# Rounding of the last conformer activation group moved from the Vector engine to the Scalar engine

A Trainium2 kernel in raw Bass, reviewed for correctness before it was run.

## The reference

~~~python
import math
import jax, jax.numpy as jnp
from jax import lax
import numpy as np
D_MODEL = 2048
BATCH = 1
SEQ = 256
DEPTH = 1
DEC_BATCH = 8
DEC_SEQ = 8
PAST_LEN = 2048
PAGE_SIZE = 128
D_MIX = 2 * D_MODEL
D_SSM = D_MIX // 2
D_CONV = D_MIX - D_SSM
SSD_HEAD_DIM = 64
SSD_HEADS = D_SSM // SSD_HEAD_DIM
SSD_GROUPS = 4
SSD_REP = SSD_HEADS // SSD_GROUPS
SSD_STATE = 128
SSD_CONV_W = 4
SSD_CHUNK = 128
D_XBC = D_SSM + 2 * SSD_GROUPS * SSD_STATE
CONF_CONV_W = 31
D_FF = 4 * D_MODEL
Z_END = D_SSM
XBC_END = Z_END + D_XBC
DT_END = XBC_END + SSD_HEADS
N_IN = DT_END + 2 * D_CONV
EPS = 1e-6
kernel_name = "hymba_ssd_conformer_sandwich_decoder_step"
def rmsnorm(x, w):
    xf = x.astype(jnp.float32)
    r = lax.rsqrt(jnp.mean(xf * xf, axis=-1, keepdims=True) + EPS)
    return (xf * r).astype(x.dtype) * w
def layernorm(x, w, b):
    xf = x.astype(jnp.float32)
    mu = jnp.mean(xf, axis=-1, keepdims=True)
    var = jnp.mean(jnp.square(xf - mu), axis=-1, keepdims=True)
    return ((xf - mu) * lax.rsqrt(var + EPS)).astype(x.dtype) * w + b
def causal_depthwise_conv(u, buf, w, b):
    ext = jnp.concatenate([buf.astype(u.dtype), u], axis=1)
    ch = u.shape[-1]
    out = lax.conv_general_dilated(ext, w[:, None, :].astype(u.dtype), window_strides=(1,), padding='VALID',
                                   dimension_numbers=('NWC', 'WIO', 'NWC'), feature_group_count=ch)
    new_buf = ext[:, -(w.shape[0] - 1):]
    return out + b, new_buf
def ssd_scan(x, dt, A, B, C, h0):
    b, l = x.shape[:2]
    q = min(SSD_CHUNK, l)
    nc = -(-l // q)
    pad = nc * q - l
    if pad:
        padf = lambda a: jnp.pad(a, [(0, 0), (0, pad)] + [(0, 0)] * (a.ndim - 2))
        x, dt, B, C = padf(x), padf(dt), padf(B), padf(C)
    x = x.reshape(b, nc, q, *x.shape[2:])
    dt = dt.reshape(b, nc, q, *dt.shape[2:])
    B = B.reshape(b, nc, q, *B.shape[2:])
    C = C.reshape(b, nc, q, *C.shape[2:])
    cum = jnp.cumsum(dt * A, axis=2)
    causal = jnp.tril(jnp.ones((q, q), dtype=bool))[None, None, :, :, None, None]
    seg = cum[:, :, :, None] - cum[:, :, None, :]
    Lmat = jnp.exp(jnp.where(causal, seg, -jnp.inf))
    CB = jnp.einsum('bcign,bcjgn->bcijg', C, B)
    W = CB[..., None] * Lmat * dt[:, :, None]
    y_diag = jnp.einsum('bcijgr,bcjgrp->bcigrp', W, x)
    decay_to_end = jnp.exp(cum[:, :, -1:] - cum)
    chunk_states = jnp.einsum('bcjgn,bcjgr,bcjgrp->bcgrpn', B, decay_to_end * dt, x)
    chunk_decay = jnp.exp(cum[:, :, -1])
    def step(h, inp):
        d, s = inp
        return d[..., None, None] * h + s, h
    h_final, h_starts = lax.scan(step, h0, (jnp.moveaxis(chunk_decay, 1, 0), jnp.moveaxis(chunk_states, 1, 0)))
    h_starts = jnp.moveaxis(h_starts, 0, 1)
    y_off = jnp.einsum('bcign,bcgrpn->bcigrp', C, h_starts) * jnp.exp(cum)[..., None]
    y = (y_diag + y_off).reshape(b, nc * q, *x.shape[3:])[:, :l]
    return y, h_final
def mixer(u, h0, ssd_buf, conf_buf, w_in, ssd_conv_w, ssd_conv_b, dt_bias, a_log, d_skip, ssd_norm_w,
          conf_conv_w, conf_conv_b, conf_norm_w, conf_norm_b, w_out):
    b, l, _ = u.shape
    dtype = u.dtype
    proj = u @ w_in
    z = proj[..., :Z_END]
    xbc = proj[..., Z_END:XBC_END]
    dt_raw = proj[..., XBC_END:DT_END]
    glu = proj[..., DT_END:]
    xbc_c, new_ssd_buf = causal_depthwise_conv(xbc, ssd_buf, ssd_conv_w, ssd_conv_b)
    xbc_c = jax.nn.silu(xbc_c)
    xs = xbc_c[..., :D_SSM]
    Bm = xbc_c[..., D_SSM:D_SSM + SSD_GROUPS * SSD_STATE]
    Cm = xbc_c[..., D_SSM + SSD_GROUPS * SSD_STATE:]
    dt = jax.nn.softplus(dt_raw.astype(jnp.float32) + dt_bias.astype(jnp.float32))
    A = -jnp.exp(a_log.astype(jnp.float32))
    x5 = xs.astype(jnp.float32).reshape(b, l, SSD_GROUPS, SSD_REP, SSD_HEAD_DIM)
    y, h_new = ssd_scan(x5, dt.reshape(b, l, SSD_GROUPS, SSD_REP), A.reshape(SSD_GROUPS, SSD_REP),
                        Bm.astype(jnp.float32).reshape(b, l, SSD_GROUPS, SSD_STATE),
                        Cm.astype(jnp.float32).reshape(b, l, SSD_GROUPS, SSD_STATE),
                        h0.astype(jnp.float32).reshape(b, SSD_GROUPS, SSD_REP, SSD_HEAD_DIM, SSD_STATE))
    y = y + d_skip.astype(jnp.float32).reshape(SSD_GROUPS, SSD_REP)[..., None] * x5
    g = y.reshape(b, l, D_SSM) * jax.nn.silu(z.astype(jnp.float32))
    g = g.reshape(b, l, SSD_GROUPS, D_SSM // SSD_GROUPS)
    g = g * lax.rsqrt(jnp.mean(g * g, axis=-1, keepdims=True) + EPS)
    ssd_out = g.reshape(b, l, D_SSM).astype(dtype) * ssd_norm_w
    v = glu[..., :D_CONV] * jax.nn.sigmoid(glu[..., D_CONV:])
    vc, new_conf_buf = causal_depthwise_conv(v, conf_buf, conf_conv_w, conf_conv_b)
    conf_out = jax.nn.silu(layernorm(vc, conf_norm_w, conf_norm_b))
    mix = jnp.concatenate([ssd_out, conf_out], axis=-1) @ w_out
    h_new = h_new.reshape(b, SSD_HEADS, SSD_HEAD_DIM, SSD_STATE).astype(dtype)
    return mix, h_new, new_ssd_buf, new_conf_buf
def trunk(x, st_ssm, st_ssd_conv, st_conf, w_in, ssd_conv_w, ssd_conv_b, dt_bias, a_log, d_skip, ssd_norm_w,
          conf_conv_w, conf_conv_b, conf_norm_w, conf_norm_b, w_out, norm_pre_mix, norm_post_mix,
          norm_pre_mlp, norm_post_mlp, w_up, w_down):
    new_ssm, new_sc, new_cc = [], [], []
    for i in range(DEPTH):
        mix, h_new, sbuf, cbuf = mixer(rmsnorm(x, norm_pre_mix[i]), st_ssm[i], st_ssd_conv[i], st_conf[i],
                                       w_in[i], ssd_conv_w[i], ssd_conv_b[i], dt_bias[i], a_log[i], d_skip[i],
                                       ssd_norm_w[i], conf_conv_w[i], conf_conv_b[i], conf_norm_w[i],
                                       conf_norm_b[i], w_out[i])
        x = x + rmsnorm(mix, norm_post_mix[i])
        hid = jnp.square(jax.nn.relu(rmsnorm(x, norm_pre_mlp[i]) @ w_up[i]))
        x = x + rmsnorm(hid @ w_down[i], norm_post_mlp[i])
        new_ssm.append(h_new)
        new_sc.append(sbuf)
        new_cc.append(cbuf)
    return x, jnp.stack(new_ssm), jnp.stack(new_sc), jnp.stack(new_cc)
def setup_inputs(seed: int = 0) -> dict:
    key = jax.random.key(seed)
    ks = jax.random.split(key, 24)
    nrm = lambda k, s, sc: jax.random.normal(k, s, jnp.float32) * sc
    dt0 = jnp.exp(jax.random.uniform(ks[8], (DEPTH, SSD_HEADS), jnp.float32) * (math.log(0.1) - math.log(0.001)) + math.log(0.001))
    dt_bias = dt0 + jnp.log(-jnp.expm1(-dt0))
    a_log = jnp.log(jax.random.uniform(ks[9], (DEPTH, SSD_HEADS), jnp.float32, 1.0, 16.0))
    return {
        "x_prompt": nrm(ks[0], (BATCH, SEQ, D_MODEL), 1.0),
        "x_sample": nrm(ks[1], (DEC_BATCH, DEC_SEQ, D_MODEL), 1.0),
        "state_ssm": nrm(ks[2], (DEPTH, DEC_BATCH, SSD_HEADS, SSD_HEAD_DIM, SSD_STATE), 0.3),
        "state_ssd_conv": nrm(ks[3], (DEPTH, DEC_BATCH, SSD_CONV_W - 1, D_XBC), 1.0),
        "state_conformer_conv": nrm(ks[4], (DEPTH, DEC_BATCH, CONF_CONV_W - 1, D_CONV), 0.5),
        "w_in": nrm(ks[5], (DEPTH, D_MODEL, N_IN), D_MODEL ** -0.5),
        "ssd_conv_w": nrm(ks[6], (DEPTH, SSD_CONV_W, D_XBC), SSD_CONV_W ** -0.5),
        "ssd_conv_b": nrm(ks[7], (DEPTH, D_XBC), 0.02),
        "dt_bias": dt_bias,
        "a_log": a_log,
        "d_skip": 1.0 + nrm(ks[10], (DEPTH, SSD_HEADS), 0.1),
        "ssd_norm_w": 1.0 + nrm(ks[11], (DEPTH, D_SSM), 0.05),
        "conf_conv_w": nrm(ks[12], (DEPTH, CONF_CONV_W, D_CONV), CONF_CONV_W ** -0.5),
        "conf_conv_b": nrm(ks[13], (DEPTH, D_CONV), 0.02),
        "conf_norm_w": 1.0 + nrm(ks[14], (DEPTH, D_CONV), 0.05),
        "conf_norm_b": nrm(ks[15], (DEPTH, D_CONV), 0.02),
        "w_out": nrm(ks[16], (DEPTH, D_MIX, D_MODEL), D_MIX ** -0.5),
        "norm_pre_mix": 1.0 + nrm(ks[17], (DEPTH, D_MODEL), 0.05),
        "norm_post_mix": 1.0 + nrm(ks[18], (DEPTH, D_MODEL), 0.05),
        "norm_pre_mlp": 1.0 + nrm(ks[19], (DEPTH, D_MODEL), 0.05),
        "norm_post_mlp": 1.0 + nrm(ks[20], (DEPTH, D_MODEL), 0.05),
        "w_up": nrm(ks[21], (DEPTH, D_MODEL, D_FF), D_MODEL ** -0.5),
        "w_down": nrm(ks[22], (DEPTH, D_FF, D_MODEL), D_FF ** -0.5),
    }
def reference(x_prompt, x_sample, state_ssm, state_ssd_conv, state_conformer_conv, w_in, ssd_conv_w, ssd_conv_b,
              dt_bias, a_log, d_skip, ssd_norm_w, conf_conv_w, conf_conv_b, conf_norm_w, conf_norm_b, w_out,
              norm_pre_mix, norm_post_mix, norm_pre_mlp, norm_post_mlp, w_up, w_down):
    weights = (w_in, ssd_conv_w, ssd_conv_b, dt_bias, a_log, d_skip, ssd_norm_w, conf_conv_w, conf_conv_b,
               conf_norm_w, conf_norm_b, w_out, norm_pre_mix, norm_post_mix, norm_pre_mlp, norm_post_mlp,
               w_up, w_down)
    dt_p = x_prompt.dtype
    b = x_prompt.shape[0]
    zero_ssm = jnp.zeros((DEPTH, b, SSD_HEADS, SSD_HEAD_DIM, SSD_STATE), dt_p)
    zero_sc = jnp.zeros((DEPTH, b, SSD_CONV_W - 1, D_XBC), dt_p)
    zero_cc = jnp.zeros((DEPTH, b, CONF_CONV_W - 1, D_CONV), dt_p)
    y_prompt, p_ssm, p_sc, p_cc = trunk(x_prompt, zero_ssm, zero_sc, zero_cc, *weights)
    y_sample, s_ssm, s_sc, s_cc = trunk(x_sample, state_ssm, state_ssd_conv, state_conformer_conv, *weights)
    return (y_prompt, y_sample, p_ssm, p_sc, p_cc, s_ssm, s_sc, s_cc)
_drawn_inputs = setup_inputs
def setup_inputs(seed=0):
    import zlib
    import numpy as np
    out = dict(_drawn_inputs(seed))
    spreads = {}
    factors = {'conf_conv_b': 3.335, 'conf_norm_b': 6.93}
    for name, (base, spread) in spreads.items():
        noise = np.random.default_rng([zlib.crc32(name.encode()), seed]).standard_normal(out[name].shape)
        drawn = base * np.exp(spread * noise) if base else spread * noise
        out[name] = __import__('jax').numpy.asarray(drawn.astype(out[name].dtype))
    for name, factor in factors.items():
        out[name] = (out[name] * factor).astype(out[name].dtype)
    return out
~~~

## The kernel before

This version passed the check below.

Parts that the change does not touch are left out, as marked.

~~~python
from contextlib import ExitStack
import numpy as np
import concourse.bass as bass
from concourse import mybir
F32 = mybir.dt.float32
F32R = mybir.dt.float32r
BF16 = mybir.dt.bfloat16
ALU = mybir.AluOpType
ACT = mybir.ActivationFunctionType
ds = bass.ds
P = 128
D = 2048
NT = D // P
SEQ = 256
NB, DS = 8, 8
TOK = SEQ + NB * DS
HEADS, HD, GROUPS, STATE = 32, 64, 4, 128
D_XBC = D + 2 * GROUPS * STATE
NX = D_XBC // P
TAPS, XTAPS = 31, 4
HALO, XHALO = TAPS - 1, XTAPS - 1
D_FF = 4 * D
COL_Z, COL_XBC, COL_DT, COL_GLU = 0, D, D + D_XBC, D + D_XBC + HEADS
EPS = 1e-6
PEXT = HALO + SEQ
SEXT = HALO + DS
VLEN = PEXT + NB * SEXT
XPEXT = XHALO + SEQ
XSEXT = XHALO + DS
XLEN = XPEXT + NB * XSEXT
VNEW = HALO + NB * DS
XNEW = XHALO + NB * XHALO
R_CONV, R_VEC = 0, 31
R_CB, R_NW, R_NB, R_SSD, R_POSTMIX, R_PREMLP, R_DSKIP, R_POSTMLP = range(31, 39)
NROW = 39
Q_GLU, Q_XBC, Q_Z, Q_WC, Q_WS, Q_MLP = 0, 16, 28, 36, 44, 52
Q_END = Q_MLP + 4 * 16
WS_FIRST = ((0, 0), (0, 1), (1, 0), (1, 1), (0, 2), (1, 2), (0, 3), (1, 3))
OUT_BANKS, COL_BANKS = (4, 5, 6, 0, 1, 2, 3), (7, 0, 1)
OUT_BLOCKS = ((0, 0), (0, 1), (1, 0), (1, 1), (0, 2), (2, 0), (2, 1), (3, 0), (3, 1), (2, 2))
NEW_BANKS = (2, 3, 6, 7)
# ... lines 42 to 60 left out
def build(nc, x_prompt, x_sample, state_ssm, state_ssd_conv, state_conf, w_in, ssd_conv_w, ssd_conv_b,
# ... lines 62 to 64 left out
    with ExitStack() as ctx:
        def sem(name):
            return ctx.enter_context(nc.semaphore(name))
        slab = ctx.enter_context(nc.sbuf_tensor("slab", [P, 53200], F32, align_bytes=64))
# ... lines 69 to 78 left out
        a_off = 0
        ahi = place("ahi", [P, NT, TOK], F32R)
        alo = place("alo", [P, NT, TOK], F32R)
        cf = place("cf", [P, NT, TOK], at=NT * TOK)
        raw = place("raw", [P, 4, 4, 256])
        whi = place("whi", [P, 4, 4, 256], F32R)
# ... lines 85 to 175 left out
        ps = ctx.enter_context(nc.psum_tensor("ps", [P, 8, 512], F32))
        roots = nc.dram_tensor("token_roots", (1, TOK), F32, kind="Internal").ap()
        x1_dram = nc.dram_tensor("x1_rows", (TOK, D), F32, kind="Internal").ap()
        cums = nc.dram_tensor("running_sums", (2, HEADS, TOK), F32, kind="Internal").ap()
# ... lines 180 to 182 left out
        lo_done = [sem(f"lo_done{s}") for s in range(4)]
        ahi_done, act_ready = sem("ahi_done"), sem("act_ready")
        read_act, read_dve = sem("read_act"), sem("read_dve")
        pool_turn = sem("pool_turn")
# ... lines 187 to 207 left out
        xconv_done, xb_done, xw_ready, xwt_done, xtok_ready, xout = (
            sem("xconv_done"), sem("xb_done"), sem("xw_ready"), sem("xwt_done"), sem("xtok_ready"), sem("xout"))
        mean_mm, cent_done, sq_ready, sq_added, sq_used, var_root, cn_done, silu_done = (
            sem("mean_mm"), sem("cent_done"), sem("sq_ready"), sem("sq_added"), sem("sq_used"),
            sem("var_root"), sem("cn_done"), sem("silu_done"))
        bt_trans, btok_ready, bm_ready, cb_done = (
            sem("bt_trans"), sem("btok_ready"), sem("bm_ready"), sem("cb_done"))
# ... lines 215 to 582 left out
        def _(act):
# ... lines 584 to 620 left out
            def x_hi(t):
                act.activation(ahi[:, t, :], ps[:, 4 + t % 4, 0:TOK], ACT.Copy, scale=pmx[:, t:t + 1]
                               ).then_inc(ahi_done, 1)
            def x_keep(t):
                act.activation(xt0[:, t, :], ps[:, 4 + t % 4, 0:TOK], ACT.Copy).then_inc(x_copied, 1)
# ... lines 626 to 789 left out
            def z(i):
                for c in range(8):
# ... lines 792 to 800 left out
                    if c == 7:
                        z_silu(i, 1)
            def square_group(gg):
                act.wait_ge(cent_done, gg + 1)
                if gg == 3:
                    act.wait_ge(sq_added, 1)
                buf = sqb[gg if gg < 3 else 1]
                act.activation(buf[:, :, 0:SEQ], v_prompt(4 * gg, 4, 0, SEQ), ACT.Square)
                for n in range(4):
                    last = act.activation(seqs(buf[:, n, SEQ:TOK]), v_sample1(4 * gg + n, 0, DS), ACT.Square)
                last.then_inc(sq_ready, 1)
            act.wait_ge(cums_stored, 32)
# ... lines 813 to 821 left out
                                  ).then_inc(ecb_in[slot], 16)
            def load_h0(T, slot):
                act.dma_start(h0[:, slot], state_ssm[0].rearrange("b (t e) p n -> (e p) t b n", e=2)[:, T]
                              ).then_inc(h0_in[slot], 16)
            def conf_silu(gg):
                act.wait_ge(cn_done, gg + 1)
                for t in range(4 * gg, 4 * gg + 4):
                    w, b = par[:, t, R_NW:R_NW + 1], par[:, t, R_NB:R_NB + 1]
                    tile = cf[:, t, :]
                    last = act.activation(tile, tile, ACT.Silu, bias=b, scale=w)
                last.then_inc(silu_done, 1)
            act.wait_ge(vout, 2 * 16 * 8)
            act.wait_ge(xout, 2 * 16 * 6)
            load_sums(0, 0)
            for c in range(8):
                ahead(Q_Z, 3, c)
                if c == 2:
                    square_group(0)
                    square_group(1)
                if c == 3:
                    square_group(2)
                    square_group(3)
                    expect_root()
                if c == 5:
                    act.wait_ge(sq_used, 1)
                    root(rb[:], ps[:, 5, 0:TOK])
                    load_h0(0, 0)
                    load_h0(1, 1)
                if c == 6:
                    z_silu(3, 0)
            conf_silu(0)
            conf_silu(1)
            z_silu(3, 1)
            conf_silu(2)
            def pad_b(i):
                act.activation(pair_rows(pad[:, 2, :]), by_pair(xb[:, NT + i, SEQ:TOK]), ACT.Copy
                               ).then_inc(bpad_ready, 1)
            def pad_x(T):
                act.activation(pair_rows(pad[:, T % 2, :]), by_pair(xb[:, T, SEQ:TOK]), ACT.Copy
                               ).then_inc(xpad_ready, 1)
            def decay(T):
                w = wgt[T % 2]
                act.wait_ge(wgt_in[T % 2], 16 * (T // 2 + 1))
                for e in range(2):
                    for c in range(3):
                        lo, hi = c * P, min((c + 1) * P, TOK)
                        last = act.activation(w[:, e, lo:hi], w[:, e, lo:hi], ACT.Relu, scale=-1.0,
                                              bias=tcol[:, c, 2 * T + e:2 * T + e + 1])
                last.then_inc(span_done, 1)
                act.wait_ge(span_done, T + 1)
                act.activation(w[:], w[:], ACT.Exp, scale=-1.0).then_inc(exp_done, 1)
            def gate_keep(g):
                act.wait_ge(gn_mm, g + 1)
                act.activation(gss[:, g, :], ps[:, 5, 0:TOK], ACT.Copy).then_inc(gn_kept, 1)
            def gate_root(g):
                act.wait_ge(gn_kept, g + 1)
                act.activation(gss[:, g, :], gss[:, g, :], ACT.Sqrt, bias=eps[:, 0:1], scale=float(GROUPS)
                               ).then_inc(rooted, 1)
            def gate_hi(g):
                act.wait_ge(gn_done, g + 1)
                for t in range(4 * g, 4 * g + 4):
                    act.activation(ghi[:, t, :], zg[:, t, :], ACT.Copy, scale=par[:, t, R_SSD:R_SSD + 1]
                                   ).then_inc(ghi_done, 1)
            def wc(i, final=False):
                for j in range(4):
                    T = 4 * i + j
                    first = isinstance(i, int) and i == 0 and j == 0
                    ahead(Q_WC, i, 2 * j)
                    if j == 0:
                        act.wait_ge(bt_trans, i + 1)
                        act.activation(btok[:], ps[:, 7, :].rearrange("p (c n) -> p c n", c=4), ACT.Copy
                                       ).then_inc(btok_ready, 1)
                    decay(T)
                    act.wait_ge(h0_trans, T + 1)
                    act.activation(h0t[:, 0:4, :], ps[:, 6, :].rearrange("p (b n) -> p b n", b=4), ACT.Copy)
                    act.activation(h0t[:, 4:8, :], ps[:, 7, :].rearrange("p (b n) -> p b n", b=4), ACT.Copy
                                   ).then_inc(h0t_ready, 1)
                    if not first:
                        act.wait_ge(hnew_done, T)
                    if not (first or final and j == 3):
                        load_h0(T + 1, (j + 1) % 2)
                    if j == 1 and i >= 1:
                        gate_keep(i - 1)
                    ahead(Q_WC, i, 2 * j + 1)
                    if j == 0 and i >= 2:
                        gate_hi(i - 2)
                    if not first:
                        act.wait_ge(y_read, T)
                    if not (final and j == 3):
                        load_sums(T + 1, (j + 1) % 2)
                        pad_x(T + 1)
                        if j == 3:
                            pad_b(i + 1)
                    if first:
                        conf_silu(3)
                    if j % 2:
                        p = j // 2
                        act.wait_ge(weights_used, 4 * (Q_WC + 2 * i + p) + 4)
                        act.activation(mix[:, ds(4 * i + 2 * p, 2), :], gemm_bank(0), ACT.Copy
                                       ).then_inc(read_act, 1)
                    if j == 1 and i >= 1:
                        gate_root(i - 1)
            act.wait_ge(dt_ready, 1)
            act.wait_ge(xb_done, 12)
            act.wait_ge(msum_done, 1)
            act.wait_ge(pad_zero, 1)
            pad_b(0)
            pad_x(0)
            for i in range(3):
                wc(i)
            wc(3, final=True)
            ahead(Q_WS, 0, 0)
            gate_hi(2)
            for c in range(1, 4):
                ahead(Q_WS, 0, c)
            gate_keep(3)
            gate_root(3)
            ahead(Q_WS, 0, 4)
            gate_hi(3)
            for c in range(5, 8):
                ahead(Q_WS, 0, c)
            with act.Fori(1, 4) as i:
                for c in range(8):
                    ahead(Q_WS, i, c)
            expect_root()
            ahead(Q_MLP, 0, 0)
            for n in range(2):
                act.wait_ge(mix_last, n + 1)
                act.activation(sqm[:, n, :], mix[:, NT - 2 + n, :], ACT.Square).then_inc(sqm_done, 1)
            act.wait_ge(rms_mm, 1)
            root(q1[:], ps[:, 4, 0:TOK])
            ahead(Q_MLP, 0, 1)
            def square_x1(g):
                act.activation(sqx[:, 4 * g:4 * g + 4, :], mix[:, 4 * g:4 * g + 4, :], ACT.Square
                               ).then_inc(sqx_done, 1)
            def keep_rows(r):
                act.wait_ge(x1_trans, r + 1)
                act.wait_ge(rq_done, 2)
                bank, kept = (4 if r % 2 else 6), rows4[r // 2][:, :, 256 * (r % 2):256 * (r % 2) + 256]
                for c in range(2):
                    act.activation(kept[:, c, :], ps[:, bank, 256 * c:256 * c + 256], ACT.Copy, scale=sx[:, c:c + 1])
                act.activation(kept[0:64, 2, :], ps[0:64, bank + 1, 0:256], ACT.Copy, scale=sx[0:64, 2:3]
                               ).then_inc(x1_rows, 1)
            for t in range(NT):
                act.wait_ge(xp_done, t + 1)
                act.activation(ahi[:, t, :], mix[:, t, :], ACT.Copy, scale=par[:, t, R_PREMLP:R_PREMLP + 1]
                               ).then_inc(ahi_done, 1)
                if t % 4 == 3:
                    square_x1(t // 4)
                if t in (5, 6, 9, 10):
                    ahead(Q_MLP, 0, {5: 2, 6: 3, 9: 4, 10: 5}[t])
                if t == NT - 1:
                    ahead(Q_MLP, 0, 6)
                if t % 2 and t >= 3:
                    keep_rows(t // 2 - 1)
            act.wait_ge(hout_out, 16 * NT)
            act.wait_ge(pst_out, 16 * NT)
            def hidden(q, i, p):
                n = 8 * q + 2 * i + p
                act.wait_ge(rh_done, n + 1)
                act.activation(hs[:], rh[:], ACT.Square).then_inc(hs_done, 1)
                act.wait_ge(hs_done, n + 1)
                act.activation(hhi[:, ds(4 * i + 2 * p, 2), :], hs[:], ACT.Copy).then_inc(hhi_done, 1)
            def up(q, i, c0=0):
                for c in range(c0, 8):
                    ahead(q_up(q), i, c)
                    if c % 4 == 3:
                        hidden(q, i, c // 4)
            def scaled(t):
                act.activation(yw[t // 12][:, t % 12, :], ya[:, t, :], ACT.Copy,
                               scale=par[:, t, R_POSTMLP:R_POSTMLP + 1]).then_inc(yw_done, 1)
            def last_down(i):
                for c in range(8):
                    if i < 3 or c < 6:
                        ahead(q_down(3), i, c)
                    if c in (0, 4) and 2 * i + c // 4:
                        r = 2 * i + c // 4 - 1
                        act.wait_ge(read_dve, 32 + r + 1)
                        scaled(2 * r)
                        scaled(2 * r + 1)
            def down(q, i, last=False):
                for c in range(8):
                    if not (last and c >= 6):
                        ahead(q_down(q), i, c)
                    if c % 4 == 3 and isinstance(q, int) and q == 0:
                        p = c // 4
                        act.wait_ge(weights_used, 4 * (q_down(q) + 2 * i + p) + 4)
                        act.activation(ya[:, ds(4 * i + 2 * p, 2), :], gemm_bank(p), ACT.Copy
                                       ).then_inc(read_act, 1)
            ahead(Q_MLP, 0, 7)
            keep_rows(7)
# ... lines 1013 to 1057 left out
        def _(dve):
# ... lines 1059 to 1083 left out
            def in_lo(t):
                dve.wait_ge(ahi_done, t + 1)
                tile = ps[:, 4 + t, 0:TOK] if t < 4 else xt0[:, t, :]
                dve.scalar_tensor_tensor(out=alo[:, t, :], in0=tile, scalar=pmx[:, t:t + 1],
                                         in1=ahi[:, t, :].bitcast(F32), op0=ALU.mult, op1=ALU.subtract
                                         ).then_inc(act_ready, 1)
            def first_split(s):
# ... lines 1091 to 1181 left out
            CUTS = [30, 30, 26, 22, 18, 13, 9, 4, 0]
# ... lines 1183 to 1186 left out
                if c == 1:
                    dve.wait_ge(conv_begun, j + 1)
                acc = (vacc()[:, 0:SEQ], seqs(vacc()[:, SEQ:TOK]))
                for k in range(CUTS[c] - 1, CUTS[c + 1] - 1, -1):
                    src = (vx[:, j, k:k + SEQ], v_sample1(j, k, k + DS))
                    for s in range(2):
                        if k < TAPS - 2:
                            dve.wait_ge(dve_step, part_at[s])
                        ins = dve.scalar_tensor_tensor(
                            out=acc[s] if k else src[s], in0=src[s], scalar=par[:, j, R_CONV + k:R_CONV + k + 1],
                            in1=acc[s], op0=ALU.mult, op1=ALU.add)
                        if k == 0 and s == 1:
                            ins.then_inc(conv_turn, 1)
                        else:
                            part_at[s] = st.inc(ins)
            CONV_STEPS = 2 * (TAPS - 1) - 1
            def glu(i):
                for c in range(8):
                    if i > 1:
                        ahead(Q_GLU, i, c, shared=True)
                    conv(i - 1, c)
                    if c == 4:
                        for part in DT_PARTS[i - 1]:
                            dt_part(part)
                    if c == 7:
                        make_v(i)
            ahead(Q_GLU, 0, 6)
            make_v(0)
            DT_PARTS = ((0,), (), (1,), (2,), (3,), (4,), ())
            dve.wait_ge(par_done, 1)
            dve.wait_ge(halo_zero, 1)
            dve.wait_ge(cst_done, 2)
            glu(1)
            dve.wait_ge(cst_done, NT)
            for i in range(2, 8):
                glu(i)
            def xconv(i, p):
                dve.wait_ge(xacc_begun, 2 * i + p + 1)
                last_at = [0] * 2
                for k in range(XTAPS - 2, -1, -1):
                    for n in range(2):
                        t = 4 * i + 2 * p + n
                        acc = xacc(n)[:, 0:XLEN - XHALO]
                        if k < XTAPS - 2:
                            dve.wait_ge(dve_step, last_at[n])
                        ins = dve.scalar_tensor_tensor(out=acc, in0=xe[:, p, n, k:k + XLEN - XHALO],
                                                       scalar=sw[:, t, k:k + 1], in1=acc, op0=ALU.mult,
                                                       op1=ALU.add)
                        if k == 0 and n == 1:
                            ins.then_inc(xconv_done, 1)
                        else:
                            last_at[n] = st.inc(ins)
            XCONV_STEPS = 2 * (XTAPS - 1) - 1
            def xbc(i):
                for c in range(8):
                    ahead(Q_XBC, i, c, shared=True)
                    if c == 0 and not (isinstance(i, int) and i == 0):
                        xconv(i - 1, 1)
                    conv(7 + i, c)
                    if c == 3:
                        xconv(i, 0)
            xbc(0)
            with dve.Fori(1, 6) as i:
                st.enter(i, 1, CONV_STEPS + 2 * XCONV_STEPS)
                xbc(i)
                st.leave(5)
            def z(i):
                for c in range(8):
                    ahead(Q_Z, i, c, shared=True)
                    if c == 0 and isinstance(i, int) and i == 0:
                        xconv(5, 1)
                    conv(13 + i, c)
            z(0)
            with dve.Fori(1, 3) as i:
                st.enter(i, 1, CONV_STEPS)
                z(i)
                st.leave(2)
            row = ps[:, 4, 0:TOK]
            row_p = row[:, 0:SEQ].unsqueeze(1).to_broadcast([P, 4, SEQ])
            row_s = seqs(row[:, SEQ:TOK]).unsqueeze(1).to_broadcast([P, 4, NB, DS])
            def center(gg):
                v = v_prompt(4 * gg, 4, 0, SEQ)
                dve.tensor_tensor(v, v, row_p, ALU.subtract)
                v = v_sample(4 * gg, 4, 0, DS)
                dve.tensor_tensor(v, v, row_s, ALU.subtract).then_inc(cent_done, 1)
            def normalize(gg):
                dve.wait_ge(weights_used, 4 * (Q_WC - 1) + gg + 1)
                out = cf[:, 4 * gg:4 * gg + 4, :]
                dve.tensor_tensor(out[:, :, 0:SEQ], v_prompt(4 * gg, 4, 0, SEQ), row_p, ALU.mult)
                dve.tensor_tensor(out[:, :, SEQ:TOK].rearrange("p n (b j) -> p n b j", b=NB),
                                  v_sample(4 * gg, 4, 0, DS), row_s, ALU.mult).then_inc(cn_done, 1)
            def conf_act(gg):
                dve.wait_ge(silu_done, gg + 1)
                t = 4 * gg
                out = cf[:, t:t + 4, :]
                dve.tensor_copy(ahi[:, t:t + 4, :], out).then_inc(ahi_done, 4)
                dve.wait_ge(ahi_done, NT + 4 * gg + 4)
                dve.tensor_tensor(alo[:, t:t + 4, :], out, ahi[:, t:t + 4, :].bitcast(F32), ALU.subtract
                                  ).then_inc(act_ready, 4)
            ahead(Q_Z, 3, 0)
            dve.wait_ge(mean_mm, 1)
            dve.wait_ge(conv_turn, NT + 1)
            for gg in range(4):
                center(gg)
            for n in range(3):
                dve.wait_ge(sq_ready, n + 2)
                if n:
                    dve.wait_ge(sq_added, n)
                dve.tensor_tensor(sqb[0][:], sqb[0][:], sqb[n + 1 if n < 2 else 1][:], ALU.add
                                  ).then_inc(sq_added, 1)
            dve.wait_ge(sq_added, 3)
            dve.tensor_tensor(sqb[0][:, 0:2, :], sqb[0][:, 0:2, :], sqb[0][:, 2:4, :], ALU.add).then_inc(sq_added, 1)
            ahead(Q_Z, 3, 4)
            dve.wait_ge(rooted, 2)
            dve.reciprocal(row, rb[:]).then_inc(var_root, 1)
            dve.wait_ge(var_root, 1)
            normalize(0)
            normalize(1)
            ahead(Q_Z, 3, 7)
            conf_act(0)
            normalize(2)
            normalize(3)
            dve.wait_ge(cn_done, 4)
            dve.memset(pad[:], 0.0).then_inc(pad_zero, 1)
            conf_act(1)
            xt3 = ps[:, 4, 0:384].rearrange("p (c h d) -> p c h d", c=3, h=2)
            def gate_scale(g):
                dve.wait_ge(rooted, 3 + g)
                dve.reciprocal(gss[:, g, :], gss[:, g, :]).then_inc(gn_root, 1)
            def gate_mult(g):
                dve.wait_ge(gn_root, g + 1)
                dve.tensor_tensor(zg[:, 4 * g:4 * g + 4, :], zg[:, 4 * g:4 * g + 4, :],
                                  gss[:, g, :].unsqueeze(1).to_broadcast([P, 4, TOK]), ALU.mult
                                  ).then_inc(gn_done, 1)
            def gate_lo(g):
                for t in range(4 * g, 4 * g + 4):
                    dve.wait_ge(ghi_done, t + 1)
                    dve.scalar_tensor_tensor(out=glo[:, t, :], in0=zg[:, t, :], scalar=par[:, t, R_SSD:R_SSD + 1],
                                             in1=ghi[:, t, :].bitcast(F32), op0=ALU.mult, op1=ALU.subtract
                                             ).then_inc(gact_ready, 1)
            def wc(i):
                for j in range(4):
                    T = 4 * i + j
                    first = isinstance(i, int) and i == 0 and j == 0
                    if not first:
                        ahead(Q_WC, i, 2 * j)
                    dve.wait_ge(xtile_trans, T + 1)
                    if not first:
                        dve.wait_ge(y_done, T)
                    dve.tensor_tensor(xd[:].rearrange("p c (h d) -> p c h d", h=2), xt3,
                                      tcol[:, :, ds(HEADS + 2 * T, 2)].unsqueeze(3).to_broadcast([P, 3, 2, HD]),
                                      ALU.mult)
                    dve.tensor_tensor(xdd[:].rearrange("p c (h d) -> p c h d", h=2), xt3,
                                      tcol[:, :, ds(2 * HEADS + 2 * T, 2)].unsqueeze(3).to_broadcast([P, 3, 2, HD]),
                                      ALU.mult).then_inc(xd_ready, 1)
                    if j == 0:
                        dve.wait_ge(cb_done, i + 1)
                        dve.tensor_tensor(cbm[:], ps[:, 2, 0:TOK], mtri[:], ALU.mult).then_inc(cb_masked, 1)
                        dve.wait_ge(cb_masked, i + 1)
                        dve.wait_ge(btok_ready, i + 1)
                        if not first:
                            dve.wait_ge(st_done, 4 * i)
                        dve.tensor_tensor(bm[:], btok[:, 3, :].unsqueeze(1).to_broadcast([P, 2, P]),
                                          pairs[:].unsqueeze(2).to_broadcast([P, 2, P]), ALU.mult
                                          ).then_inc(bm_ready, 1)
                    if first:
                        conf_act(2)
                    dve.wait_ge(exp_done, T + 1)
                    dve.tensor_tensor(wgt[j % 2][:], cbm[:].unsqueeze(1).to_broadcast([P, 2, TOK]), wgt[j % 2][:],
                                      ALU.mult).then_inc(mixw_done, 1)
                    if j == 1 and i >= 2:
                        gate_lo(i - 2)
                    if j == 2 and i >= 1:
                        gate_scale(i - 1)
                    if j == 3 and i >= 1:
                        gate_mult(i - 1)
                    ahead(Q_WC, i, 0 if first else 2 * j + 1)
                    if first:
                        ahead(Q_WC, i, 1)
                    dve.wait_ge(new_done, T + 1)
                    dve.wait_ge(ecb_in[j % 2], 32 * (T // 2 + 1))
                    if not first:
                        dve.wait_ge(hout_out, 16 * T)
                        dve.wait_ge(pst_out, 16 * T)
                    for b in range(NB):
                        col = P + DS * b + DS - 1
                        last = dve.scalar_tensor_tensor(
                            out=hout[:, b, :], in0=h0[:, j % 2, b, :], scalar=ecb[:, j % 2, col:col + 1],
                            in1=ps[:, NEW_BANKS[b // 2], (b % 2) * P:(b % 2 + 1) * P], op0=ALU.mult, op1=ALU.add)
                    last.then_inc(hnew_done, 1)
                    dve.wait_ge(st_done, T + 1)
# ... lines 1378 to 1447 left out
            def x1_lo(t):
                dve.wait_ge(ahi_done, 2 * NT + t + 1)
                dve.scalar_tensor_tensor(out=alo[:, t, :], in0=mix[:, t, :],
                                         scalar=par[:, t, R_PREMLP:R_PREMLP + 1],
                                         in1=ahi[:, t, :].bitcast(F32), op0=ALU.mult, op1=ALU.subtract
                                         ).then_inc(act_ready, 1)
            def x1_part(t):
# ... lines 1455 to 1571 left out
        def _(pe):
# ... lines 1573 to 1585 left out
            def granule_hi(pair, kq, bank, hi, lo):
                pe.wait_ge(lo_done[kq], pair + 1)
                pe.wait_ge(ahi_done, NT + 4 * kq + 4)
                for n in range(2):
                    for k in range(4):
# ... lines 1591 to 1608 left out
            def turn_x(t):
                if t < 8:
                    pe.wait_ge(x_copied, t - 3)
                else:
                    pe.wait_ge(ahi_done, t - 3)
                for c in range(3):
                    last = turn_rows(t, c)
# ... lines 1616 to 1628 left out
            TURNS = {(0, 0): (4,), (0, 1): (5, 6), (1, 0): (7,), (1, 1): (8,), (2, 0): (9,), (2, 1): (10,),
                     (3, 0): (11,), (3, 1): (12,), (4, 0): (13,), (4, 1): (14,), (5, 0): (15,)}
            def first_piece(s, kq, bank, tiles, by_tile=False):
# ... lines 1632 to 1636 left out
                if s == 0:
                    for k in range(4):
                        if k == 2:
                            pe.wait_ge(lo_done[slot], 1)
                        pe.wait_ge(ahi_done, k + 1)
                        out = ps[:, bank, 0:TOK]
                        pe.matmul(out, whi[:, slot, k, 0:P], ahi[:, k, :], start=(k == 0), stop=False)
                        pe.matmul(out, wlo[:, slot, k, 0:P], ahi[:, k, :], start=False, stop=False)
                    for k in range(4):
                        pe.wait_ge(act_ready, k + 1)
# ... lines 1647 to 1649 left out
                for n in range(1 if s == 0 else 0, tiles):
                    for k in range(4):
# ... lines 1652 to 1655 left out
                        wh, wl = whi[:, slot, k, n * P:(n + 1) * P], wlo[:, slot, k, n * P:(n + 1) * P]
                        pe.matmul(out, wh, ahi[:, kk, :], start=(kk == 0), stop=False)
                        pe.matmul(out, wh, alo[:, kk, :], start=False, stop=False)
                        last = pe.matmul(out, wl, ahi[:, kk, :], start=False, stop=(kk == NT - 1))
                    if n == tiles - 1:
                        last.then_inc(weights_used, 1)
# ... lines 1662 to 1669 left out
            pe.wait_ge(dsk_done, 1)
            pe.wait_ge(ahi_done, NT)
            for q in range(4):
                pe.transpose(ps[:, 5, 4 * TAPS * q:4 * TAPS * (q + 1)], pcv[:, q, :], ident[0:4 * TAPS, 0:4 * TAPS])
# ... lines 1674 to 1721 left out
            def glu(i):
                second = isinstance(i, int) and i == 1
                for p in range(2):
# ... lines 1725 to 1728 left out
                    for kq in range(4):
                        granule(Q_GLU + 2 * i + p, kq, 2 * p, ahi, alo)
                        c = 4 * p + kq
                        if second and c == 0:
# ... lines 1733 to 1754 left out
            def xbc(i):
                first = isinstance(i, int) and i == 0
                for p in range(2):
# ... lines 1758 to 1761 left out
                    for kq in range(4):
                        granule(Q_XBC + 2 * i + p, kq, 2 * p, ahi, alo)
                        if p == 1 and kq == 0:
                            turn_v(7) if first else turn_xw(i - 1)
# ... lines 1766 to 1768 left out
            def z(i, tail=False):
                for p in range(2):
                    pe.wait_ge(read_act, 20 + 2 * i + p - 1)
                    for kq in range(4):
                        granule(Q_Z + 2 * i + p, kq, 2 * p, ahi, alo)
                        if isinstance(i, int) and i == 0 and p == 1 and kq == 0:
                            turn_xw(5)
# ... lines 1776 to 1792 left out
            def scan_front(i, j):
                T = 4 * i + j
# ... lines 1795 to 1844 left out
            def scan_back(i, j):
                T = 4 * i + j
# ... lines 1847 to 1871 left out
            def wc(i):
                first = isinstance(i, int) and i == 0
                for j in range(4):
                    p, kq = j // 2, 2 * (j % 2)
                    new_rows = first and j < 2
                    if kq == 0:
                        pe.wait_ge(read_act, 28 + 2 * i + p if not first or p else 27)
                    (granule_hi if new_rows else granule)(Q_WC + 2 * i + p, kq, 0, ahi, alo)
                    scan_front(i, j)
                    (granule_hi if new_rows else granule)(Q_WC + 2 * i + p, kq + 1, 0, ahi, alo)
                    scan_back(i, j)
            for i in range(4):
# ... lines 1884 to 1937 left out
            def up0(q, counts):
                gemm(q_up(q), 0, ahi, alo, counts)
            def rms_x1():
                pe.wait_ge(acc_done, 2)
# ... lines 1942 to 1956 left out
            for kq in range(4):
# ... lines 1958 to 1960 left out
                for k in range(4):
                    kk = 4 * kq + k
                    turn_x1(kk)
                    pe.wait_ge(ahi_done, 2 * NT + kk + 1)
                    for p in range(2):
                        slot = 2 * (kq % 2) + p
                        for n in range(2):
                            cols = slice(n * P, (n + 1) * P)
                            out = ps[:, 2 * p + n, 0:TOK]
                            pe.matmul(out, whi[:, slot, k, cols], ahi[:, kk, :], start=(kk == 0), stop=False)
                            pe.matmul(out, wlo[:, slot, k, cols], ahi[:, kk, :], start=False, stop=False)
                    pe.wait_ge(act_ready, 2 * NT + kk + 1)
                    for p in range(2):
# ... lines 1974 to 1980 left out
            for kq in range(4):
                if kq == 1:
                    pe.wait_ge(x1_rows, 8)
                    rms_x1()
                granule(Q_MLP + 2, kq, 6, ahi, alo)
            pe.wait_ge(rh_done, 2)
            for kq in range(4):
                granule(Q_MLP + 3, kq, 2, ahi, alo)
            with pe.Fori(2, 4) as i:
                gemm(q_up(0), i, ahi, alo, lambda p: [(rh_done, 2 * i + p - 1)])
            gemm(q_down(0), 0, hhi, hlo, lambda p: [(rh_done, 7 + p)], (hid_ready, 0, 2))
            with pe.Fori(1, 4) as i:
                gemm(q_down(0), i, hhi, hlo, lambda p: [(read_act, 36 + 2 * i + p - 1)])
            def quarter(q, last_read):
                gemm(q_up(q), 0, ahi, alo, last_read)
                with pe.Fori(1, 4) as i:
                    gemm(q_up(q), i, ahi, alo, lambda p: [(rh_done, 8 * q + 2 * i + p - 1)])
                gemm(q_down(q), 0, hhi, hlo, lambda p: [(rh_done, 8 * q + 7 + p)], (hid_ready, 8 * q, 2))
                if q < 3:
# ... lines 2000 to 2057 left out
_INS = ["x_prompt", "x_sample", "state_ssm", "state_ssd_conv", "state_conformer_conv", "w_in", "ssd_conv_w",
# ... lines 2059 to 2061 left out
_OUTS = [(1, SEQ, D), (NB, DS, D), (1, 1, HEADS, HD, STATE), (1, 1, XHALO, D_XBC), (1, 1, HALO, D),
         (1, NB, HEADS, HD, STATE), (1, NB, XHALO, D_XBC), (1, NB, HALO, D)]
def kernel(**inputs):
# ... lines 2065 to 2068 left out
    for name in _INS:
        a = np.ascontiguousarray(inputs[name])
        arrays[f"in_{name}"] = a
        args.append(nc.dram_tensor(f"in_{name}", a.shape, mybir.dt.from_np(a.dtype), kind="ExternalInput").ap())
    for i, shape in enumerate(_OUTS):
        args.append(nc.dram_tensor(f"out_{i}", shape, F32, kind="ExternalOutput").ap())
    args.append(nc.dram_tensor("x_transposed", (P, NT * TOK), F32, kind="Internal").ap())
# ... lines 2076 to 2079 left out
~~~

## The change

Each conformer group of four channel tiles is normalised into `cf`, put through SiLU, then split into a float32r high part `ahi` and a residual `alo` for the output projection. The change has the Scalar engine make the high part of the last group straight after its own `conf_silu(3)`, waiting on `silu_done` for its own result. The Vector engine skips that copy in `conf_act(3)` and only forms the residual. The aim is to take a 1280-element copy off the Vector engine at the start of the scan phase, with the `ahi_done` totals unchanged.

~~~diff
--- before.py
+++ after.py
@@ -913,8 +913,10 @@
                         if j == 3:
                             pad_b(i + 1)
                     if first:
                         conf_silu(3)
+                        act.wait_ge(silu_done, 4)
+                        act.activation(ahi[:, 12:16, :], cf[:, 12:16, :], ACT.Copy).then_inc(ahi_done, 4)
                     if j % 2:
                         p = j // 2
                         act.wait_ge(weights_used, 4 * (Q_WC + 2 * i + p) + 4)
                         act.activation(mix[:, ds(4 * i + 2 * p, 2), :], gemm_bank(0), ACT.Copy
@@ -1278,9 +1280,10 @@
             def conf_act(gg):
                 dve.wait_ge(silu_done, gg + 1)
                 t = 4 * gg
                 out = cf[:, t:t + 4, :]
-                dve.tensor_copy(ahi[:, t:t + 4, :], out).then_inc(ahi_done, 4)
+                if gg < 3:
+                    dve.tensor_copy(ahi[:, t:t + 4, :], out).then_inc(ahi_done, 4)
                 dve.wait_ge(ahi_done, NT + 4 * gg + 4)
                 dve.tensor_tensor(alo[:, t:t + 4, :], out, ahi[:, t:t + 4, :].bitcast(F32), ALU.subtract
                                   ).then_inc(act_ready, 4)
             ahead(Q_Z, 3, 0)
~~~

## The check

The check is the build for the chip, then a run in the instruction-level simulator with its race detector on. The run must end, and the outputs must be finite and agree with the reference within bounds. The ways it can end:

A. it passes
B. a data race: two accesses to the same memory (SBUF, PSUM or DRAM) that nothing orders, a PSUM bank conflict among them
C. a semaphore race: a wait that different increments can meet, or an increment or clear that is not ordered with a wait and can change what the wait sees
D. deadlock or hang: instructions wait on each other for ever, whether the build finds the cycle, the simulator stops, or the run times out
E. NaN or inf turns up in an output or on the way
F. wrong values: finite, but they differ from the reference by more than the check allows
G. a read of memory that was never written or still holds another tile's data, or an access out of bounds
H. the build refuses the kernel: no space, an operand or instruction that the hardware rules do not allow, or a check of the builder such as low-precision accumulation
I. the chip stops the program with an error

## The review, before the run

**Totals on `ahi_done`.** `x_hi` brings it to NT = 16. The Vector copies for groups 0, 1 and 2 bring it to 20, 24 and 28, and the Scalar copy brings it to 32. The MLP waits begin at `2 * NT + kk + 1` = 33. The final sum is as before, so no wait starves.

**Group 3 data.** `cf` is placed at `NT * TOK`, the bytes of `alo`, so the residual is formed in place. The Vector engine may overwrite `cf[:, 12:16]` only after the Scalar engine has read it. `conf_act(3)` waits for 32, which needs all four copies. Safe.

**Overwriting `ahi[:, 12:16]`.** The last old readers are the Q_Z matmuls. `normalize(3)` waits for `weights_used` at `4 * (Q_WC - 1) + 4` and then raises `cn_done` to 4. `conf_silu(3)` waits for that before the new copy. Ordered.

**Same-engine read after write on ScalarE.** The SiLU writes `cf` and the copy reads it. `act.wait_ge(silu_done, 4)` covers this.

**Shapes and dtype.** Both operands are [128, 4, 320], fp32 in and float32r out. `x_hi` already writes `ahi` with an `ACT.Copy`. Safe.

**Deadlock.** The Scalar engine reaches the copy in j = 0 without needing `conf_act(3)`. The tensor engine's kq = 3 granule, which needs 32, comes in j = 1. No cycle.

**Least trusted: the order of increments 28 and 32.** Until now all four conformer increments came from one in-order engine, so a value named a group: 28 meant group 2 was in place. Two engines now raise the semaphore in the same window.

- Vector in `wc(0)`, j = 0: `xd`, `xdd`, `cbm`, then a wait on `btok_ready`, `bm`, and `conf_act(2)`, whose copy adds 4. It then executes `dve.wait_ge(ahi_done, NT + 4 * gg + 4)`, a wait for 28.
- Scalar in `wc(0)`, j = 0: `btok`, `decay(0)`, wait for `h0_trans`, the two `h0t` copies, `ahead`, `load_sums(1, 1)`, `pad_x(1)`, `conf_silu(3)`, then the copy that adds 4.

The question is whether any Scalar wait implies that the Vector group 2 copy has finished.

- `cn_done` at 4 and `silu_done` at 4 do not, because `cn_done` is raised before `conf_act(1)`.
- `bt_trans`, `wgt_in` and `span_done` do not involve that copy.
- The waits on `hnew_done` and `y_read` would give the order, but `if not first` skips both on this trip.
- `ahead` appears to run two granules in front, judging from the two calls dropped at the end. At c = 0 and 1 it then needs only slots freed by the previous pair.
- `h0_trans` comes from the tensor engine, in code that is not shown. It would help only if the tensor engine were ordered behind that copy before those transposes, for example by a wait for `mixw_done`. The Vector signals plausibly needed there, such as bank 4 being free or `cb_masked`, come before `conf_act(2)`.

A legal order is therefore 24, then the Scalar +4 giving 28, then the Vector +4 giving 32. In that order the Vector wait for 28 passes on the group 3 increment. The subtraction may then read `ahi[:, 8:12]` before its own copy has landed. The Trainium skill's VectorE page says that issue order alone does not make such a read safe.

`granule_hi` with kq = 2 also waits for `NT + 4 * kq + 4` = 28.

In likely timing the Vector copy lands first. The Scalar engine still has a decay, an exponential, two 512-element copies, a weight split and four SiLU tiles to run after `btok_ready`. The values would then be right, but a detector that asks for a guaranteed order would still object. The kernel keeps `read_act` and `read_dve` as separate semaphores, which fits a rule of one producer at a time.

**Numerics.** The residual is computed from the actual `ahi`, so the split stays consistent.

Chances: A 0.21, B 0.07, C 0.65, D 0.02, E 0.01, F 0.02, G 0.01, H 0.01, I 0.00.

Forecast: C

## The result

The version failed with a semaphore race.

~~~text
SemaphoreRace: Activation (I-2506) increments semaphore 112:ahi_done from 28 to 32 and is not ordered after DVE (I-6842)'s wait for it >= 24, which can be met by DVE (I-6841) (incremented it to 24) and also by this update: on hardware the wait may pass after either.
~~~

## The repair

A later version passed the same check. Against the failing version:

~~~diff
--- before.py
+++ after.py
@@ -909,18 +909,19 @@
                         act.wait_ge(y_read, T)
                     if not (final and j == 3):
                         load_sums(T + 1, (j + 1) % 2)
                         pad_x(T + 1)
                         if j == 3:
                             pad_b(i + 1)
                     if first:
                         conf_silu(3)
                         act.wait_ge(silu_done, 4)
+                        act.wait_ge(ahi_done, NT + 12)
                         act.activation(ahi[:, 12:16, :], cf[:, 12:16, :], ACT.Copy).then_inc(ahi_done, 4)
                     if j % 2:
                         p = j // 2
                         act.wait_ge(weights_used, 4 * (Q_WC + 2 * i + p) + 4)
                         act.activation(mix[:, ds(4 * i + 2 * p, 2), :], gemm_bank(0), ACT.Copy
                                        ).then_inc(read_act, 1)
                     if j == 1 and i >= 1:
                         gate_root(i - 1)
             act.wait_ge(dt_ready, 1)
~~~

## Why

**The counts.** `x_hi` raises `ahi_done` once per tile, so it stands at NT = 16 before the conformer groups. Each later `.then_inc(ahi_done, 4)` adds 4: the Vector copies of groups 0, 1 and 2 make it 20, 24 and 28. The fourth increment, for group 3, was also a Vector copy and is now on the Scalar engine:

`act.activation(ahi[:, 12:16, :], cf[:, 12:16, :], ACT.Copy).then_inc(ahi_done, 4)`

**The wait in the message.** `dve.wait_ge(ahi_done, NT + 4 * gg + 4)` is 24 for gg = 1. DVE I-6841, which raised the count to 24, is therefore the group 1 copy in `conf_act(1)`. I-6842 carries that wait, which stands in front of the residual subtraction. The Activation instruction that goes from 28 to 32 is the new copy.

**Why it is unordered.** All four conformer increments came from one engine before, each followed by its own wait, so a value named a group. The new increment adds an indistinguishable 4 from another engine.

What the Scalar engine has waited for by then reaches only part of the Vector program. `cn_done` at 4 is raised by `normalize(3)`. `act.wait_ge(pad_zero, 1)` is met by the memset just after. Both stand after `conf_act(0)` and before `conf_act(1)`. They cover the wait for 20 but not the wait for 24, which matches 24 being the one reported.

On the first trip `if not first` skips the `hnew_done` and `y_read` waits. The `h0_trans` path runs through tensor-engine code that is left out. The message implies that this path does not place the Scalar increment after the wait for 24 either.

A legal order is then: group 0 makes 20, the Scalar copy makes 24, and the wait in `conf_act(1)` passes while the group 1 copy is still in flight. In the simulated run the Scalar increment came last, from 28 to 32. The tool objected to the missing guarantee, not to a bad order that took place.

The wait for 28 in `conf_act(2)`, and the tensor engine's `pe.wait_ge(ahi_done, NT + 4 * kq + 4)` at kq = 1, rely on the same meaning of the values. The tool's message names none of them.

**The repair.** One line, `act.wait_ge(ahi_done, NT + 12)`, holds the Scalar copy until 28. The Scalar increment stands after that wait, so 28 can come only from 16 plus the three Vector copies. The group 2 copy follows I-6842 in the Vector program, so 28 also means the wait for 24 has passed. Every wait for 20, 24 or 28 regains its meaning, and 32 means all four groups. This cures the ordering.

It closes no cycle. Before `conf_act(2)` the Vector engine needs `btok_ready` from the Scalar engine, which that engine raises earlier in the same trip. The wait on `exp_done` comes after `conf_act(2)`. The repaired version passed.

`act.wait_ge(silu_done, 4)` stands in both versions and has nothing to do with the race. It orders the Scalar engine's own SiLU before its copy. The `if gg < 3` guard is also unchanged and keeps the total at 32.

**Not settled.** The runs do not show how close a real machine would come to the bad order. Nor do they show whether the checker would have reported the wait for 28 next, had the one for 24 been ordered.

## On a chip

It could do harm: if the Scalar increment overtook a Vector copy, the subtraction could read stale `ahi` in its own group, and the tensor engine could start on that group early, giving wrong values without an error. That rests on the code and on the VectorE page of the Trainium skill, which says that same-engine order does not make a read after a write safe. In the run shown the Scalar increment came last, so harm on a chip depends on timing and is not shown.

## The review in hindsight

The letter and the cause were right. The deciding step was to see that "a value named a group" before the change because one in-order engine produced all four increments, and then to ask whether any Scalar wait implies that a Vector copy, there the one of group 2, has finished.

The review named a wait one group later than the one reported. It wrote "A legal order is therefore 24, then the Scalar +4 giving 28", which takes for granted that group 1 had already been counted. The tool reported the wait for 24 in `conf_act(1)`. The review's order is legal as well, since the group 2 copy stands behind that wait in the Vector program.

Its own remark that "`cn_done` is raised before `conf_act(1)`" already showed that `cn_done` did not cover group 1. `act.wait_ge(pad_zero, 1)`, which it did not list, points to the same place: the memset stands between `conf_act(0)` and `conf_act(1)`. Finding the latest Vector instruction that the Scalar engine is known to follow, and starting from the first wait behind it, would have given 24.

## What to carry to other kernels

When one of several increments on a counting semaphore moves to another engine, the total can stay right while intermediate values stop naming their producer. Find the latest instruction of the old producer that the new one is known to follow, and suspect every later wait below the final total, on any engine, starting with the earliest. If the new producer first waits for the count that the others reach together, its increment can no longer help to meet a wait for that count or less; check that the added wait closes no cycle.
